# A change to a kernel

A Trainium2 kernel in Tile. Each change is traced through the code before it is run; then its result is given, and at the end why.

## The inputs

From the reference program:

~~~python
D_MODEL = 1024
BATCH = 1
SEQ = 2048
DEPTH = 1
CHUNK = 64
D_MIX = D_MODEL
D_SSM = D_MIX // 2
D_ATT = D_MIX - D_SSM
SSM_GROUP = 16
N_SSM_GROUPS = D_SSM // SSM_GROUP
SSM_STATE = 64
HEAD_DIM = 64
N_HEADS = D_ATT // HEAD_DIM
LEFT_CHUNKS = 8
BAND = (LEFT_CHUNKS + 1) * CHUNK
MAX_REL = 128
D_FF = -(-8 * D_MODEL // (3 * 256)) * 256
D_IN = D_SSM + 3 * D_ATT
EPS = 1e-6
DT_MIN = 1e-3
DT_MAX = 1e-1
kernel_name = "hymba_s5_chunked_attention_block"
_drawn_inputs = setup_inputs
def setup_inputs(seed: int = 0) -> dict:
    key = jax.random.key(seed)
    ks = jax.random.split(key, 24)
    f32 = jnp.float32
    L, G, P, H = DEPTH, N_SSM_GROUPS, SSM_STATE, SSM_GROUP
    def nrm(k, shape, scale):
        return jax.random.normal(k, shape, f32) * scale
    def gain(k, n):
        return 1.0 + 0.05 * jax.random.normal(k, (L, n), f32)
    lam_re = -0.5 + 0.01 * jax.random.normal(ks[3], (L, G, P), f32)
    lam_im = math.pi * jnp.arange(P, dtype=f32)[None, None, :] + 0.01 * jax.random.normal(ks[4], (L, G, P), f32)
    log_dt = jax.random.uniform(ks[5], (L, G), f32, math.log(DT_MIN), math.log(DT_MAX))
    return {
        "x": jax.random.normal(ks[0], (BATCH, SEQ, D_MODEL), f32),
        "norm_mix_g": gain(ks[1], D_MODEL),
        "w_in": nrm(ks[2], (L, D_MODEL, D_IN), D_MODEL ** -0.5),
        "ssm_lam_re": lam_re,
        "ssm_lam_im": lam_im,
        "ssm_log_dt": log_dt,
        "ssm_b_re": nrm(ks[6], (L, G, P, H), (2.0 * H) ** -0.5),
        "ssm_b_im": nrm(ks[7], (L, G, P, H), (2.0 * H) ** -0.5),
        "ssm_c_re": nrm(ks[8], (L, G, H, P), (2.0 * P) ** -0.5),
        "ssm_c_im": nrm(ks[9], (L, G, H, P), (2.0 * P) ** -0.5),
        "ssm_d": nrm(ks[10], (L, G, H), 1.0),
        "ssm_w_glu": nrm(ks[11], (L, D_SSM, D_SSM), D_SSM ** -0.5),
        "ssm_b_glu": nrm(ks[12], (L, D_SSM), 0.02),
        "attn_rel_bias": nrm(ks[13], (L, N_HEADS, 2 * MAX_REL + 1), 0.5),
        "norm_ssm_out_g": gain(ks[14], D_SSM),
        "norm_att_out_g": gain(ks[15], D_ATT),
        "w_out": nrm(ks[16], (L, D_MIX, D_MODEL), D_MIX ** -0.5),
        "norm_ffn_g": gain(ks[17], D_MODEL),
        "w_gate": nrm(ks[18], (L, D_MODEL, D_FF), D_MODEL ** -0.5),
        "w_up": nrm(ks[19], (L, D_MODEL, D_FF), D_MODEL ** -0.5),
        "w_down": nrm(ks[20], (L, D_FF, D_MODEL), D_FF ** -0.5),
        "norm_final_g": 1.0 + 0.05 * jax.random.normal(ks[21], (D_MODEL,), f32),
    }
def setup_inputs(seed=0):
    import zlib
    import numpy as np
    out = dict(_drawn_inputs(seed))
    spreads = {}
    factors = {'ssm_lam_re': 200.0,
     'ssm_b_glu': 8.0,
     'ssm_lam_im': 35.184,
     'ssm_log_dt': 40.232,
     'ssm_b_re': 49.168,
     'ssm_b_im': 49.328,
     'ssm_c_re': 49.432,
     'ssm_c_im': 49.312}
    for name, (base, spread) in spreads.items():
        noise = np.random.default_rng([zlib.crc32(name.encode()), seed]).standard_normal(out[name].shape)
        drawn = base * np.exp(spread * noise) if base else spread * noise
        out[name] = __import__('jax').numpy.asarray(drawn.astype(out[name].dtype))
    for name, factor in factors.items():
        out[name] = (out[name] * factor).astype(out[name].dtype)
    return out
~~~

## The kernel

This version passes the check below.

~~~python
import math
from contextlib import ExitStack
import concourse.bass as bass
import concourse.tile as tile
from concourse import mybir
from concourse.masks import make_identity
F32 = mybir.dt.float32
F32R = mybir.dt.float32r
I32 = mybir.dt.int32
AF = mybir.ActivationFunctionType
ALU = mybir.AluOpType
AX = mybir.AxisListType
P = 128
SEQ, D = 2048, 1024
KT = D // P
DS = 512
NG, CH, NS = 32, 16, 64
NPR = NG // 2
L = 8
NC = SEQ // L
GB, GP = 4, 2
H, HD = 8, 64
SB = 512
NSB = SEQ // SB
FF = 2816
NF = FF // P
HALF = 1024
EPS = 1e-6
LAG = 1
HTS = 9.5, 7
SW = 15
CUT = -8, -1.5, 3.2, 8, 13.3, 18.6, 24
ORDER = "sfpt"
PINA = False
X1B = 6
MAGIC = 12582912.0
class Ordered:
    def __init__(self, tc):
        self.tc = tc
    def matmul(self, *a, **b):
        return self.tc.keep_in_program_order(self.tc.nc.tensor.matmul(*a, **b))
    def transpose(self, *a, **b):
        return self.tc.keep_in_program_order(self.tc.nc.tensor.transpose(*a, **b))
class K:
    def __init__(self, tc, io):
        self.tc, self.nc, self.io = tc, tc.nc, io
        self.n = 0
        self.te = Ordered(tc)
        self.ta = self.te if PINA else tc.nc.tensor
    def t(self, pool, tag, shape, dt=F32, **kw):
        self.n += 1
        return pool.tile(list(shape), dt, tag=tag, name=f"{tag}_{self.n}", **kw)
def f32(ap):
    return ap.bitcast(F32)
def newton(k, pool, ps, n, w):
    V = k.nc.vector
    v, f, y, o = (k.t(pool, t, [P, w]) for t in ("nv", "nf", "ny", "no"))
    V.tensor_scalar(v[:], ps, 1.0 / n, EPS, op0=ALU.mult, op1=ALU.add)
    V.tensor_copy(f[:], v[:].bitcast(I32))
    V.tensor_scalar(f[:], f[:], -0.5, 1597463007.0, op0=ALU.mult, op1=ALU.add)
    V.tensor_copy(y[:].bitcast(I32), f[:])
    V.tensor_scalar(v[:], v[:], -0.5, None, op0=ALU.mult)
    for a, b in ((y, o), (o, y), (y, o)):
        V.tensor_tensor(f[:], a[:], a[:], op=ALU.mult)
        V.tensor_tensor(f[:], f[:], v[:], op=ALU.mult)
        V.scalar_tensor_tensor(b[:], f[:], 1.5, a[:], op0=ALU.add, op1=ALU.mult)
    return o
def tok_sums(k, te, ps, c, sq):
    for i in range(4):
        te.matmul(ps[:, c + i : c + i + 1], sq[:, i * P : (i + 1) * P], k.ones[:], start=True, stop=True)
def spread(k, te, pb, o, c):
    for i in range(4):
        te.matmul(pb[:, i * P : (i + 1) * P], o[:, c + i : c + i + 1].to_broadcast([P, P]), k.ident[:], start=True, stop=True)
def rstd_steps(k, te, psum, pool, tag, sq, n, out):
    nt = out.shape[-1] // P
    ps = k.t(psum, *tag)
    for i in range(nt):
        te.matmul(ps[:, i : i + 1], sq[:, i * P : (i + 1) * P], k.ones[:], start=True, stop=True)
    o = newton(k, pool, ps[:, :nt], n, nt)
    yield
    pb = k.t(psum, *tag)
    for i in range(nt):
        te.matmul(pb[:, i * P : (i + 1) * P], o[:, i : i + 1].to_broadcast([P, P]), k.ident[:], start=True, stop=True)
    k.nc.scalar.copy(out, pb[:, : nt * P])
    yield
def mm3(te, out, whi, wlo, xhi, xlo, first, last):
    te.matmul(out, whi, xhi, start=first, stop=False)
    te.matmul(out, whi, xlo, start=False, stop=False)
    te.matmul(out, wlo, xhi, start=False, stop=last)
def split(k, hi, lo, raw, lo_eng=None):
    nc = k.nc
    nc.scalar.copy(hi, raw)
    (lo_eng or nc.gpsimd).tensor_tensor(lo, raw, f32(hi), op=ALU.subtract)
def ssm_prologue(k, ident, psum, S):
    tc, nc, io = k.tc, k.nc, k.io
    V = nc.vector
    with tc.tile_pool(name="pro", bufs=1) as p:
        p2 = p
        lr, li, ld = (k.t(p, n, [P, NPR]) for n in ("lr", "li", "ld"))
        nc.sync.dma_start(lr[:], io["lam_re"])
        nc.sync.dma_start(li[:], io["lam_im"])
        nc.sync.dma_start(ld[:], io["log_dt"])
        br, bi, cr, ci = (k.t(p, n, [P, NPR, CH]) for n in ("br", "bi", "cr", "ci"))
        nc.sync.dma_start(br[:], io["b_re"])
        nc.sync.dma_start(bi[:], io["b_im"])
        nc.sync.dma_start(cr[:], io["c_re"])
        nc.sync.dma_start(ci[:], io["c_im"])
        ddt = k.t(p, "ddt", [CH, NG])
        nc.sync.dma_start(ddt[:], io["ssm_d"])
        cnt = [0]
        def sm(dt=F32):
            cnt[0] += 1
            return k.t(p, f"s{cnt[0]}", [P, NPR], dt)
        def ts(in0, s1, s2=None, op0=ALU.mult, op1=ALU.add):
            o = sm()
            if s2 is None:
                V.tensor_scalar(o[:], in0[:], s1, None, op0=op0)
            else:
                V.tensor_scalar(o[:], in0[:], s1, s2, op0=op0, op1=op1)
            return o
        def tt(a, b, op):
            o = sm()
            V.tensor_tensor(o[:], a[:], b[:], op=op)
            return o
        def stt(a, s, b, op0, op1):
            o = sm()
            V.scalar_tensor_tensor(o[:], a[:], s, b[:], op0=op0, op1=op1)
            return o
        def rnd(a, s):
            m = ts(a, s, MAGIC, ALU.mult, ALU.add)
            return ts(m, MAGIC, None, ALU.subtract)
        def poly(r, cs):
            o = ts(r, cs[0], cs[1])
            for c in cs[2:]:
                o = tt(o, r, ALU.mult)
                o = ts(o, c, None, ALU.add)
            return o
        def pow2(kk):
            f = ts(kk, 127.0, 8388608.0, ALU.add, ALU.mult)
            i = sm(I32)
            V.tensor_copy(i[:], f[:])
            return i
        def exp_(x):
            x = ts(x, -104.0, 89.0, ALU.max, ALU.min)
            kk = rnd(x, 1.4426950408889634)
            r = stt(kk, -0.693359375, x, ALU.mult, ALU.add)
            r = stt(kk, 2.12194440e-4, r, ALU.mult, ALU.add)
            e = poly(r, [1 / 5040, 1 / 720, 1 / 120, 1 / 24, 1 / 6, 0.5, 1.0, 1.0])
            k1 = ts(kk, -100.0, 100.0, ALU.max, ALU.min)
            k2 = tt(kk, k1, ALU.subtract)
            a, b = pow2(k1), pow2(k2)
            o = sm()
            V.tensor_tensor(o[:], e[:], f32(a[:]), op=ALU.mult)
            o2 = sm()
            V.tensor_tensor(o2[:], o[:], f32(b[:]), op=ALU.mult)
            return o2
        dt = exp_(ld)
        zr, zi = tt(lr, dt, ALU.mult), tt(li, dt, ALU.mult)
        er = exp_(zr)
        kk = rnd(zi, 2.0 / math.pi)
        r = stt(kk, -1.5703125, zi, ALU.mult, ALU.add)
        r = stt(kk, -4.837512969970703125e-4, r, ALU.mult, ALU.add)
        r = stt(kk, -7.54978995489188216e-8, r, ALU.mult, ALU.add)
        r2 = tt(r, r, ALU.mult)
        sp = poly(r2, [2.7557319e-6, -1.9841270e-4, 8.3333333e-3, -1.6666667e-1])
        sp = tt(sp, r2, ALU.mult)
        sn = stt(sp, 1.0, r, ALU.mult, ALU.mult)
        sn = tt(sn, r, ALU.add)
        cp = poly(r2, [-2.7557319e-7, 2.4801587e-5, -1.3888889e-3, 4.1666667e-2])
        cp = tt(cp, r2, ALU.mult)
        cp = tt(cp, r2, ALU.mult)
        cs = stt(r2, -0.5, cp, ALU.mult, ALU.add)
        cs = ts(cs, 1.0, None, ALU.add)
        k4 = rnd(kk, 0.25)
        m = stt(k4, -4.0, kk, ALU.mult, ALU.add)
        m2 = tt(m, m, ALU.mult)
        cm = ts(m2, -1.0, 7.0, ALU.mult, ALU.add)
        cm = tt(cm, m2, ALU.mult)
        cm = ts(cm, -1.0 / 6.0, 1.0, ALU.mult, ALU.add)
        sm_ = ts(m2, -1.0, 4.0, ALU.mult, ALU.add)
        sm_ = tt(sm_, m, ALU.mult)
        sm_ = ts(sm_, 1.0 / 3.0, None, ALU.mult)
        cosv = tt(tt(cs, cm, ALU.mult), tt(sn, sm_, ALU.mult), ALU.subtract)
        sinv = tt(tt(sn, cm, ALU.mult), tt(cs, sm_, ALU.mult), ALU.add)
        ar, ai = tt(er, cosv, ALU.mult), tt(er, sinv, ALU.mult)
        den = tt(tt(lr, lr, ALU.mult), tt(li, li, ALU.mult), ALU.add)
        rden = sm()
        V.reciprocal(rden[:], den[:])
        a1 = ts(ar, 1.0, None, ALU.subtract)
        fr = tt(tt(tt(a1, lr, ALU.mult), tt(ai, li, ALU.mult), ALU.add), rden, ALU.mult)
        fi = tt(tt(tt(ai, lr, ALU.mult), tt(a1, li, ALU.mult), ALU.subtract), rden, ALU.mult)
        def cmul(our, oui, xr, xi, yr, yi, shape, eng=V, neg_im=False):
            t1, t2 = k.t(p2, "cm1", [P, 1152], bufs=2), k.t(p2, "cm2", [P, 1152], bufs=2)
            n = 1
            for s in shape:
                n *= s
            def v(tl):
                a = tl[:, :n]
                if len(shape) == 3:
                    return a.rearrange("p (a b c) -> p a b c", a=shape[0], b=shape[1])
                return a.rearrange("p (a b) -> p a b", a=shape[0])
            eng.tensor_tensor(v(t1), xr, yr, op=ALU.mult)
            eng.tensor_tensor(v(t2), xi, yi, op=ALU.mult)
            eng.tensor_tensor(our, v(t1), v(t2), op=ALU.subtract)
            t3, t4 = k.t(p2, "cm1", [P, 1152], bufs=2), k.t(p2, "cm2", [P, 1152], bufs=2)
            eng.tensor_tensor(v(t3), xr, yi, op=ALU.mult)
            eng.tensor_tensor(v(t4), xi, yr, op=ALU.mult)
            eng.tensor_tensor(oui, v(t3), v(t4), op=ALU.add)
        bbr, bbi = k.t(p, "bbr", [P, NPR, CH]), k.t(p, "bbi", [P, NPR, CH])
        def bc(a, n):
            return a.unsqueeze(2).to_broadcast([P, NPR, n])
        cmul(bbr[:], bbi[:], bc(fr[:], CH), bc(fi[:], CH), br[:], bi[:], [NPR, CH])
        pr, pi = k.t(p, "pr", [P, NPR, 9]), k.t(p, "pi", [P, NPR, 9])
        V.memset(pr[:, :, 0:1], 1.0)
        V.memset(pi[:, :, 0:1], 0.0)
        V.tensor_copy(pr[:, :, 1:2], ar[:].unsqueeze(2))
        V.tensor_copy(pi[:, :, 1:2], ai[:].unsqueeze(2))
        def extend(tr, ti, base, n):
            def b(a):
                return a[:, :, base : base + 1].to_broadcast([P, NPR, n])
            o = 1 if tr.shape[2] == 9 else 0
            cmul(tr[:, :, base + 1 : base + 1 + n], ti[:, :, base + 1 : base + 1 + n],
                 tr[:, :, o : o + n], ti[:, :, o : o + n], b(tr), b(ti), [NPR, n])
        extend(pr, pi, 1, 1)
        extend(pr, pi, 2, 2)
        extend(pr, pi, 4, 4)
        prr, pir = k.t(p, "prr", [P, NPR, L]), k.t(p, "pir", [P, NPR, L])
        for e in range(L):
            V.tensor_copy(prr[:, :, e : e + 1], pr[:, :, L - 1 - e : L - e])
            V.tensor_copy(pir[:, :, e : e + 1], pi[:, :, L - 1 - e : L - e])
        a8 = S["a8"]
        V.tensor_copy(a8[:, 0, :, 0:1], pr[:, :, 8:9])
        V.tensor_copy(a8[:, 1, :, 0:1], pi[:, :, 8:9])
        for b_ in (0, 1, 3, 7):
            extend(a8[:, 0], a8[:, 1], b_, b_ + 1)
        for nm, s in (("sw1", 0), ("sw16", 15)):
            V.tensor_scalar(S[nm][:, 0, :], a8[:, 1, :, s], -1.0, None, op0=ALU.mult)
            V.tensor_copy(S[nm][:, 1, :], a8[:, 1, :, s])
        def pw(t_, a, b):
            return t_[:, :, a:b].unsqueeze(3).to_broadcast([P, NPR, b - a, CH])
        def ch(t_, n):
            return t_[:].unsqueeze(2).to_broadcast([P, NPR, n, CH])
        vr, vi = k.t(p, "wv0", [P, NPR, 9, CH]), k.t(p, "wv1", [P, NPR, 9, CH])
        for a, b in ((0, 4), (4, 8), (8, 9)):
            cmul(vr[:, :, a:b], vi[:, :, a:b], pw(pr, a, b), pw(pi, a, b), ch(cr, b - a), ch(ci, b - a), [NPR, b - a, CH])
        V.tensor_scalar(vi[:], vi[:], -1.0, None, op0=ALU.mult)
        for g2 in range(2):
            rows = slice(g2 * NS, (g2 + 1) * NS)
            for c, vt in ((0, vr), (1, vi)):
                nc.sync.dma_start(
                    S["v"][:, g2, c].rearrange("q n m -> n q m"), vt[rows].rearrange("n q k c -> n q (k c)"))
            for c, bt in ((0, bbr), (1, bbi)):
                nc.sync.dma_start(S["bb"][:, g2, c].rearrange("q n m -> n q m"), bt[rows])
        wt = [k.t(p, f"wv{i}", [P, NPR, L, CH]) for i in range(2)]
        for a, b in ((0, 4), (4, 8)):
            cmul(wt[0][:, :, a:b], wt[1][:, :, a:b], pw(prr, a, b), pw(pir, a, b), ch(bbr, b - a), ch(bbi, b - a), [NPR, b - a, CH])
        for b_ in range(4):
            bst = k.t(p2, "bst", [P, 8, 2, NS])
            for q in range(4):
                ps = k.t(psum, "pp", [P, 2, P])
                for c in range(2):
                    nc.tensor.transpose(ps[:, c, :], wt[c][:, 4 * b_ + q].rearrange("p j c -> p (j c)"), ident[:])
                for c in range(2):
                    nc.scalar.copy(bst[:, 2 * q : 2 * q + 2, c, :], ps[:, c, :].rearrange("p (g n) -> p g n", g=2))
            nc.sync.dma_start(S["bst"][b_], bst[:].rearrange("p g c n -> p (g c n)"))
        bb = k.t(p, "bbg", [P, NG, CH])
        nc.sync.dma_start(bb[:], S["bb"].rearrange("q g c n m -> (c n) (q g) m"))
        dm = k.t(p, "dm", [CH, NG, CH])
        V.tensor_tensor(dm[:], ident[:CH, :CH].unsqueeze(1).to_broadcast([CH, NG, CH]),
                        ddt[:].unsqueeze(2).to_broadcast([CH, NG, CH]), op=ALU.mult)
        for b_ in range(4):
            gs = slice(8 * b_, 8 * b_ + 8)
            vg = k.t(p2, "vg", [P, 8, 9 * CH])
            nc.sync.dma_start(vg[:], S["v"].rearrange("q g c n m -> (c n) (q g) m")[:, gs])
            kt = k.t(p2, "kt", [CH, 8, 2, P])
            nc.gpsimd.memset(kt[:, :, 0, :], 0.0)
            for g0 in (0, 4):
                ps = k.t(psum, "pp", [P, 4, P])
                for g in range(4):
                    nc.tensor.matmul(ps[:CH, g, :], bb[:, 8 * b_ + g0 + g, :], vg[:, g0 + g, : 8 * CH], start=True, stop=True)
                nc.scalar.copy(kt[:, g0 : g0 + 4, 1, :], ps[:CH])
            V.tensor_tensor(kt[:, :, 1, :CH], kt[:, :, 1, :CH], dm[:, gs], op=ALU.add)
            nc.sync.dma_start(S["kt"][:, gs].rearrange("c g m -> c (g m)"), kt[:].rearrange("c g a m -> c (g a m)"))
def u_phase(k, ident, S):
    tc, nc, io = k.tc, k.nc, k.io
    with ExitStack() as cx:
        p1 = cx.enter_context(tc.tile_pool(name="u1", bufs=1))
        p2 = cx.enter_context(tc.tile_pool(name="u2", bufs=2))
        p3 = cx.enter_context(tc.tile_pool(name="u3", bufs=4))
        psum = cx.enter_context(tc.tile_pool(name="ups", bufs=6, space=bass.MemoryType.PSUM))
        psum2 = cx.enter_context(tc.tile_pool(name="ups2", bufs=2, space=bass.MemoryType.PSUM))
        wh, wl = k.t(p1, "wuh", [P, KT, DS], F32R), k.t(p1, "wul", [P, KT, DS], F32R)
        rsn = S["rsn"][:].rearrange("p (c j) -> p j c", j=L)
        te = k.te
        X, ST = {}, {}
        def prep(b, each=None):
            acc = k.t(p2, "acc", [P, 512])
            X[b] = []
            for q in range(KT):
                if b == 0:
                    raw = k.t(p2, "raw", [P, DS])
                    nc.sync.dma_start(raw[:], io["w_in"][q * P : (q + 1) * P, :DS])
                    nc.scalar.activation(wh[:, q, :], raw[:], AF.Copy, scale=k.gm[:, q : q + 1])
                    nc.vector.scalar_tensor_tensor(wl[:, q, :], raw[:], k.gm[:, q : q + 1], f32(wh[:, q, :]),
                                                   op0=ALU.mult, op1=ALU.subtract)
                xt = k.t(p3, "xt", [P, 512])
                nc.sync.dma_start(xt[:], io["xp"][q * P : (q + 1) * P, 2 * b : 2 * b + 2, :].rearrange("p j c -> p (j c)"))
                hi, lo = k.t(p2, f"hi{q}", [P, 512], F32R), k.t(p2, f"lo{q}", [P, 512], F32R)
                nc.scalar.copy(hi[:], xt[:])
                (nc.gpsimd if q % 2 else nc.vector).tensor_tensor(lo[:], xt[:], f32(hi[:]), op=ALU.subtract)
                X[b].append((hi, lo))
                sq = acc if q == 0 else k.t(p2, "sq", [P, 512])
                nc.scalar.activation(sq[:], xt[:], AF.Square)
                if q:
                    nc.gpsimd.tensor_tensor(acc[:], acc[:], sq[:], op=ALU.add)
                if each:
                    each(q)
            ST[b] = acc
        def mm(b, f, ps, q):
            fs = slice(f * P, (f + 1) * P)
            mm3(te, ps[:], wh[:, q, fs], wl[:, q, fs], X[b][q][0][:], X[b][q][1][:], q == 0, q == KT - 1)
        def sums(b):
            ps = k.t(psum, "ps", [P, 512])
            tok_sums(k, te, ps, 0, ST[b])
            ST[b] = newton(k, p2, ps[:, :4], D, 4)
        def spread_(b):
            ps = k.t(psum, "ps", [P, 512])
            spread(k, te, ps, ST[b], 0)
            nc.scalar.copy(rsn[:, 2 * b : 2 * b + 2, :], ps[:].rearrange("p (j c) -> p j c", j=2))
        def evac(b, f, ps):
            us = k.t(p2, "us", [P, 2, NC])
            nc.vector.tensor_tensor(us[:], ps[:].rearrange("p (j c) -> p j c", j=2), rsn[:, 2 * b : 2 * b + 2, :], op=ALU.mult)
            nc.sync.dma_start(S["u"][f * P : (f + 1) * P, 2 * b : 2 * b + 2, :], us[:])
        def group(b, f):
            ps = k.t(psum, "ps", [P, 512])
            for q in range(KT):
                mm(b, f, ps, q)
            return ps
        pss = [k.t(psum, "ps", [P, 512]) for _ in range(4)]
        def first(q):
            for f in range(4):
                mm(0, f, pss[f], q)
        prep(0, first)
        sums(0)
        for b in range(1, 4):
            prep(b)
            p0 = group(b, 0)
            if b == 1:
                spread_(0)
                for f in range(4):
                    evac(0, f, pss[f])
            sums(b)
            p1 = group(b, 1)
            spread_(b)
            evac(b, 0, p0)
            evac(b, 1, p1)
            for f in (2, 3):
                evac(b, f, group(b, f))
        ssm_prologue(k, ident, psum2, S)
def ssm_unit(k, p, psum, S, b, eng):
    nc = k.nc
    F = GB * CH
    U = k.t(p, "U", [P, GB, NC])
    for j in range(L):
        nc.sync.dma_start(U[j * CH : (j + 1) * CH], S["u"][b * F : (b + 1) * F, j, :].rearrange("(g c) t -> c g t", c=CH))
    gs = slice(GB * b, GB * b + GB)
    bst = k.t(p, "Bst", [P, GB, P])
    nc.sync.dma_start(bst[:].rearrange("p g m -> p (g m)"), S["bst"][b // 2][:, (b % 2) * GB * P : (b % 2 + 1) * GB * P])
    tm = k.t(p, "Tm", [P, GB, P])
    for i in range(L):
        nc.sync.dma_start(tm[i * CH : (i + 1) * CH], S["kt"][:, gs, P - CH * i : 2 * P - CH * i])
    vm = k.t(p, "Vm", [P, GB, P])
    nc.sync.dma_start(vm[:], S["v"].rearrange("q g c n m -> (c n) (q g) m")[:, gs, CH:])
    yield
    X = k.t(p, "X", [P, 2, GP, NC])
    for q in range(GP):
        ps = k.t(psum, "pj", [P, 2, NC], bufs=2)
        for g2 in range(2):
            k.ta.matmul(ps[:, g2, :], bst[:, 2 * q + g2, :], U[:, 2 * q + g2, :], start=True, stop=True)
        for g2 in range(2):
            for c in range(2):
                nc.scalar.copy(X[g2 * NS : (g2 + 1) * NS, c, q, :], ps[c * NS : (c + 1) * NS, g2, :])
        yield
    a8 = S["a8"]
    qs = slice(GP * b, GP * b + GP)
    X5 = X[:].rearrange("p r q (k s) -> p r q k s", s=16)
    def step(dst, src, ar, aw, n):
        t = k.t(p, "st1", [P, 2, GP, 16])
        t2 = k.t(p, "st2", [P, 2, GP, 16])
        eng.tensor_tensor(t[:, :, :, :n], src, ar, op=ALU.mult)
        eng.tensor_tensor(t2[:, :, :, :n], src[:, ::-1], aw, op=ALU.mult)
        eng.tensor_tensor(dst, dst, t[:, :, :, :n], op=ALU.add)
        eng.tensor_tensor(dst, dst, t2[:, :, :, :n], op=ALU.add)
    def cst(idx, sw, n):
        ar = a8[:, 0, qs, idx].unsqueeze(1).to_broadcast([P, 2, GP])
        ar = ar.unsqueeze(3).to_broadcast([P, 2, GP, n])
        aw = S[sw][:, :, qs].unsqueeze(3).to_broadcast([P, 2, GP, n])
        return ar, aw
    c1 = cst(0, "sw1", 16)
    for s in range(1, 16):
        step(X5[:, :, :, :, s], X5[:, :, :, :, s - 1], *c1, 16)
        yield
    c16 = cst(15, "sw16", 1)
    for kb in range(1, 16):
        step(X5[:, :, :, kb : kb + 1, 15], X5[:, :, :, kb - 1 : kb, 15], *c16, 1)
        yield
    for c in range(2):
        for e in range(2):
            t = k.t(p, "fx", [P, GP, 15, 15])
            E = X5[:, e, :, 0:15, 15].unsqueeze(3).to_broadcast([P, GP, 15, 15])
            pw = a8[:, c if e == 0 else 1 - c, qs, 0:15].unsqueeze(2).to_broadcast([P, GP, 15, 15])
            eng.tensor_tensor(t[:], E, pw, op=ALU.mult)
            eng.tensor_tensor(X5[:, c, :, 1:16, 0:15], X5[:, c, :, 1:16, 0:15], t[:],
                              op=ALU.subtract if e == 1 and c == 0 else ALU.add)
            yield
    XG = k.t(p, "XG", [P, GB, NC])
    XGv = XG[:].rearrange("p (q g) c -> p q g c", g=2)
    nc.gpsimd.memset(XG[:, :, 0:1], 0.0)
    for g2 in range(2):
        for c in range(2):
            nc.sync.dma_start(XGv[c * NS : (c + 1) * NS, :, g2, 1:], X[g2 * NS : (g2 + 1) * NS, c, :, : NC - 1])
    for _ in range(4):
        yield
    Y = k.t(p, "X", [P, GB, NC])
    for q in range(GP):
        ps = k.t(psum, "pj", [P, 2, NC], bufs=2)
        for g2 in range(2):
            g = 2 * q + g2
            k.ta.matmul(ps[:, g2, :], tm[:, g, :], U[:, g, :], start=True, stop=False)
            k.ta.matmul(ps[:, g2, :], vm[:, g, :], XG[:, g, :], start=False, stop=True)
        nc.scalar.copy(Y[:, 2 * q : 2 * q + 2, :], ps[:])
        if q == GP - 1:
            for j in range(L):
                nc.sync.dma_start(S["y"][b * F : (b + 1) * F, j, :].rearrange("(g c) t -> c g t", c=CH), Y[j * CH : (j + 1) * CH])
        yield
SSM_N = 1 + GP + 15 + 15 + 4 + 4 + GP
class Unit:
    def __init__(self, gen, n, s0, s1, pre=0):
        self.gen, self.n, self.s0, self.s1, self.pre, self.done = gen, n, s0, s1, pre, 0
    def advance(self, s):
        if s < self.s0 - self.pre:
            return
        want = 1
        if s >= self.s0:
            want += -(-(self.n - 1) * (s - self.s0 + 1) // (self.s1 - self.s0))
        if s >= self.s1 - 1:
            want = self.n + 1
        while self.done < want:
            self.done += 1
            if next(self.gen, self) is self:
                self.done = 1 << 30
def att_phase(k, ident, S):
    tc, nc, io = k.tc, k.nc, k.io
    with ExitStack() as cx:
        aw = cx.enter_context(tc.tile_pool(name="aw", bufs=1))
        aa = cx.enter_context(tc.tile_pool(name="aa", bufs=1))
        pv = cx.enter_context(tc.tile_pool(name="av", bufs=8))
        sp = cx.enter_context(tc.tile_pool(name="ssm", bufs=1))
        psum = cx.enter_context(tc.tile_pool(name="aps", bufs=1, space=bass.MemoryType.PSUM))
        psum2 = cx.enter_context(tc.tile_pool(name="aps2", bufs=2, space=bass.MemoryType.PSUM))
        hT, vts, qk = {}, {}, {}
        def load_w(src, f):
            raw = k.t(aw, "raw", [P, 1024], bufs=2)
            nc.sync.dma_start(raw[:].rearrange("p (q f) -> p q f", f=f), src.rearrange("(q p) f -> p q f", p=P))
            wh, wl = k.t(aw, "wh", [P, 1024], F32R, bufs=4), k.t(aw, "wl", [P, 1024], F32R, bufs=4)
            split(k, wh[:], wl[:], raw[:], k.wlo_eng)
            return wh, wl
        def hT_unit(sb):
            hT[sb] = hi, lo = [[k.t(aw, f"{n}{q}", [P, SB], F32R) for q in range(KT)] for n in ("hi", "lo")]
            ts = slice(sb * SB, (sb + 1) * SB)
            xts = []
            def load(q):
                xts.append(k.t(aw, "xt", [P, SB], bufs=3))
                nc.sync.dma_start(xts[q][:], io["xt"][q * P : (q + 1) * P, ts])
            for q in range(2):
                load(q)
            for q in range(KT):
                yield
                if q + 2 < KT:
                    load(q + 2)
                xt = xts[q]
                nc.vector.scalar_tensor_tensor(xt[:], xt[:], k.gm[:, q : q + 1], S["rsn"][:, ts], op0=ALU.mult, op1=ALU.mult)
                nc.scalar.copy(hi[q][:], xt[:])
                nc.gpsimd.tensor_tensor(lo[q][:], xt[:], f32(hi[q][:]), op=ALU.subtract)
            yield
        HT_N = 2 + KT
        def qk_unit(sb, pr):
            ws = [load_w(io["w_in"][:, c0 : c0 + P], P) for c0 in (DS + pr * P, 2 * DS + pr * P)]
            yield
            hi, lo = hT[sb]
            ts = [(k.t(aa, "q2h", [P, SB], F32R, bufs=3), k.t(aa, "q2l", [P, SB], F32R, bufs=3), k.t(aa, "k2", [P, 2 * SB], F32R, bufs=3)) for _ in range(2)]
            qk[sb, pr] = ts
            if sb > 0:
                for hh in range(2):
                    nc.sync.dma_start(f32(ts[hh][2][:, :SB]), S["k"][(sb - 1) % 2, 2 * pr + hh])
            for c in range(2):
                ps = k.t(psum, "pj", [P, 512], bufs=2)
                wh, wl = ws[c]
                for q in range(KT):
                    cs = slice(q * P, (q + 1) * P)
                    mm3(k.ta, ps[:], wh[:, cs], wl[:, cs], hi[q][:], lo[q][:], q == 0, q == KT - 1)
                    if q < KT - 1:
                        yield
                for hh in range(2):
                    q2h, q2l, k2 = ts[hh]
                    a = slice(hh * 64, hh * 64 + 64)
                    o = slice(64 - hh * 64, 128 - hh * 64)
                    if c == 0:
                        nc.scalar.activation(q2h[a, :], ps[a, :], AF.Copy, scale=-0.125)
                        nc.vector.scalar_tensor_tensor(q2l[a, :], ps[a, :], -0.125, f32(q2h[a, :]), op0=ALU.mult, op1=ALU.subtract)
                        nc.sync.dma_start(f32(q2h[o, :]), f32(q2h[a, :]))
                        nc.sync.dma_start(f32(q2l[o, :]), f32(q2l[a, :]))
                    else:
                        nc.scalar.copy(k2[a, SB:], ps[a, :])
                        nc.vector.tensor_tensor(k2[o, SB:], ps[a, :], f32(k2[a, SB:]), op=ALU.subtract)
                        if sb < NSB - 1:
                            nc.sync.dma_start(S["k"][sb % 2, 2 * pr + hh], f32(k2[:, SB:]))
                yield
        QK_N = 1 + 2 * KT
        def v_unit(sb, fh):
            for i in range(4):
                vts[4 * sb + i, fh] = k.t(pv, f"v{fh}", [P, H // 2, 2 * HD], F32R)
            c0 = 3 * DS + fh * 256
            ws = [load_w(io["w_in"][r * 512 : (r + 1) * 512, c0 : c0 + 256], 256) for r in range(2)]
            yield
            hi, lo = hT[sb]
            for i in range(4):
                ps = k.t(psum, "pj", [P, 256], bufs=2)
                ic = slice(i * P, (i + 1) * P)
                for q in range(KT):
                    cs = slice((q % 4) * 256, (q % 4 + 1) * 256)
                    wh, wl = (w[:, cs] for w in ws[q // 4])
                    k.ta.matmul(ps[:], hi[q][:, ic], wh, start=q == 0, stop=False)
                    k.ta.matmul(ps[:], hi[q][:, ic], wl, start=False, stop=False)
                    k.ta.matmul(ps[:], lo[q][:, ic], wh, start=False, stop=q == KT - 1)
                    if q % 2 and q < KT - 1:
                        yield
                vt = vts[4 * sb + i, fh]
                pv3 = ps[:].rearrange("p (h d) -> p h d", h=4)
                nc.scalar.copy(vt[:, :, :HD], pv3)
                nc.vector.tensor_tensor(vt[:, :, HD:], pv3, f32(vt[:, :, :HD]), op=ALU.subtract)
                yield
        V_N = 1 + 4 * 4
        class Head:
            pass
        def scores(st):
            sb, pr, hh, qp = st
            h = 2 * pr + hh
            if qp == 0:
                hd = st_head[sb, h] = Head()
                hd.nb = k.t(aa, "nb", [P, 640], bufs=2)
                nc.sync.dma_start(hd.nb[:], bass.AP(S["nb"].tensor, S["nb"].offset + h * 768 + 1, [[1, P], [1, 640]]))
                nc.gpsimd.memset(hd.nb[0:64, 0:64], 1e30)
                nc.gpsimd.memset(hd.nb[64:128, 576:640], 1e30)
                hd.s = {}
                hd.p = None
            hd = st_head[sb, h]
            q2h, q2l, k2 = qk[sb, pr][hh]
            k0 = max(qp, 4) if sb == 0 else qp
            nk = (qp + 5 - k0) * P
            half = nk // 2 if nk > 512 else nk
            nch = nk // half
            ps = k.t(psum2, "sc", [P, 2, 512])
            for c in range(nch):
                cols = slice(k0 * P + c * half, k0 * P + (c + 1) * half)
                for n, q2 in ((0, q2h), (1, q2l)):
                    k.ta.matmul(ps[:, c, :half], q2[:, qp * P : (qp + 1) * P], k2[:, cols], start=n == 0, stop=n == 1)
            s = k.t(aa, "s", [P, 640], bufs=4)
            mn, sm, rs = (k.t(aa, n, [P, 1], bufs=4) for n in ("mn", "sm", "rs"))
            nc.vector.tensor_tensor_reduce(
                s[:, :nk].rearrange("p (a b) -> p a b", a=nch), ps[:, :nch, :half],
                hd.nb[:, nk - 1 :: -1].rearrange("p (a b) -> p a b", a=nch), 1.0, 3e38, ALU.add, ALU.min, mn[:])
            nc.scalar.activation(s[:, :nk], s[:, :nk], AF.Exp, bias=mn[:], scale=-1.0, accum_out=sm[:])
            nc.vector.reciprocal(rs[:], sm[:])
            nc.gpsimd.tensor_scalar(s[:, :nk], s[:, :nk], rs[:], 1.0, op0=ALU.mult, op1=ALU.mult)
            hd.s[qp] = s, k0
        def transp(st):
            sb, pr, hh, qp = st
            hd = st_head[sb, 2 * pr + hh]
            if qp == 0:
                hd.p = k.t(aa, "pth", [P, 5, 4, P], F32R), k.t(aa, "ptl", [P, 5, 4, P], F32R)
            pth, ptl = hd.p
            s, k0 = hd.s.pop(qp)
            pt = k.t(psum, "pt", [P, 5, P], bufs=1)
            for kb in range(k0, qp + 5):
                k.ta.transpose(pt[:, kb % 5, :], s[:, (kb - k0) * P : (kb - k0 + 1) * P], ident[:])
            runs = [(0, 5)] if sb else ([(4, 5)] if qp == 0 else [(4, 5), (0, qp)])
            for a, b in runs:
                nc.scalar.copy(pth[:, a:b, qp, :], pt[:, a:b, :])
                nc.vector.tensor_tensor(ptl[:, a:b, qp, :], pt[:, a:b, :], f32(pth[:, a:b, qp, :]), op=ALU.subtract)
        def pv_head(st):
            sb, pr, hh, _ = st
            h = 2 * pr + hh
            pth, ptl = st_head[sb, h].p
            if hh == 0:
                yas[sb, pr] = k.t(aa, "ya", [P, SB])
            ya = yas[sb, pr]
            yp = k.t(psum, "pj", [P, 512], bufs=2)
            kbs = [4] + [kb for kb in (range(5, 8) if sb == 0 else (0, 1, 2, 3, 5, 6, 7))]
            for n, kb in enumerate(kbs):
                a, b = max(0, kb - 4), min(3, kb) + 1
                vt = vts[4 * (sb - 1) + kb, h // 4][:, h % 4, :]
                for m, px in ((0, pth), (1, ptl)):
                    k.ta.matmul(yp[:, a * P : b * P], vt, px[:, kb % 5, a:b, :].rearrange("p a b -> p (a b)"),
                                     start=n == 0 and m == 0, stop=n == len(kbs) - 1 and m == 1)
            yt = k.t(aa, "yt", [64, SB])
            nc.scalar.copy(yt[:], yp[64:128, :])
            nc.vector.tensor_tensor(ya[hh * 64 : hh * 64 + 64, :], yp[0:64, :], yt[:], op=ALU.add)
            if hh == 1:
                nc.sync.dma_start(S["ya"][sb, pr * P : (pr + 1) * P, :], ya[:])
        def after(s):
            if s >= LAG + 1 and steps[s - LAG - 1][3] == 3:
                pv_head(steps[s - LAG - 1])
            if LAG <= s < len(steps) + LAG:
                transp(steps[s - LAG])
        st_head, yas = {}, {}
        steps = [(sb, pr, hh, qp) for sb in range(NSB) for pr in range(4) for hh in range(2) for qp in range(4)]
        for g in hT_unit(0), qk_unit(0, 0):
            for _ in g:
                pass
        units = []
        for sb in range(NSB):
            g0 = sb * 32
            if sb > 0:
                units += [Unit(hT_unit(sb), HT_N, g0 - HTS[0], g0 - HTS[1], 2), Unit(qk_unit(sb, 0), QK_N, g0 + CUT[0], g0 + CUT[1], 3)]
            units += [Unit(v_unit(sb, 0), V_N, g0 + CUT[1], g0 + CUT[2], 2), Unit(qk_unit(sb, 1), QK_N, g0 + CUT[2], g0 + CUT[3], 2),
                      Unit(qk_unit(sb, 2), QK_N, g0 + CUT[3], g0 + CUT[4], 2), Unit(v_unit(sb, 1), V_N, g0 + CUT[4], g0 + CUT[5], 2),
                      Unit(qk_unit(sb, 3), QK_N, g0 + CUT[5], g0 + CUT[6], 2)]
        for b in range(NG // GB):
            units.append(Unit(ssm_unit(k, sp, psum, S, b, k.ssm_eng), SSM_N, 2 + SW * b, 2 + SW * (b + 1)))
        N = len(steps)
        for s in range(N + LAG + 1):
            for o in ORDER:
                if o == "s" and s < N:
                    scores(steps[s])
                elif o == "t" and LAG <= s < N + LAG:
                    transp(steps[s - LAG])
                elif o == "p" and s >= LAG + 1 and steps[s - LAG - 1][3] == 3:
                    pv_head(steps[s - LAG - 1])
                elif o == "f" and s < N:
                    for u in units:
                        u.advance(s)
def mix_phase(k, psum, S):
    tc, nc, io = k.tc, k.nc, k.io
    te = k.te
    with ExitStack() as cx:
        my = cx.enter_context(tc.tile_pool(name="my", bufs=1))
        mz = cx.enter_context(tc.tile_pool(name="mz", bufs=1))
        mx = cx.enter_context(tc.tile_pool(name="mx", bufs=1))
        gs, ga, bg = (k.t(mz, n, [P, 4]) for n in ("gs", "ga", "bg"))
        nc.sync.dma_start(gs[:], io["g_ssm"])
        nc.sync.dma_start(ga[:], io["g_att"])
        nc.sync.dma_start(bg[:], io["b_glu"])
        BIG = ("big", [P, 1024])
        W, Wg = {}, {}
        def load_wg():
            for q in range(4):
                wgh, wgl = Wg[q] = k.t(my, f"wgh{q}", [P, DS], F32R), k.t(my, f"wgl{q}", [P, DS], F32R)
                raw = k.t(mz, "sg", [P, DS], bufs=4)
                nc.sync.dma_start(raw[:], io["w_glu"][q * P : (q + 1) * P, :])
                split(k, wgh[:], wgl[:], raw[:], nc.vector)
        def load_wo():
            for n, q in enumerate((4, 5, 6, 7, 0, 1, 2, 3)):
                W[q] = k.t(mx, f"woh{q}", [P, D], F32R), k.t(mx, f"wol{q}", [P, D], F32R)
                raw = k.t(mx, "xt", [P, 1024], bufs=2)
                nc.sync.dma_start(raw[:], io["w_out"][q * P : (q + 1) * P, :])
                split(k, W[q][0][:], W[q][1][:], raw[:], nc.vector if n % 2 else nc.gpsimd)
        def squares(src):
            sq = k.t(mz, "sq", [P, SB], bufs=2)
            for f in range(4):
                if f == 0:
                    nc.scalar.activation(sq[:], src[f], AF.Square)
                else:
                    t = k.t(mz, "sg", [P, SB], bufs=4)
                    nc.scalar.activation(t[:], src[f], AF.Square)
                    nc.gpsimd.tensor_tensor(sq[:], sq[:], t[:], op=ALU.add)
            return sq
        class B:
            pass
        def load(sb):
            b = B()
            b.ya = [k.t(my, f"ya{f}", [P, SB], bufs=2) for f in range(4)]
            b.ys = [k.t(my, f"ys{f}", [P, SB], bufs=2) for f in range(4)]
            b.g = []
            for f in range(4):
                fs = slice(f * P, (f + 1) * P)
                yr = k.t(my, f"yr{f}", [P, L, 64])
                nc.sync.dma_start(yr[:], S["y"][fs, :, sb * 64 : (sb + 1) * 64])
                nc.sync.dma_start(b.ya[f][:], S["ya"][sb, fs])
                nc.scalar.activation(b.ys[f][:].rearrange("p (c j) -> p c j", j=L), yr[:].rearrange("p j c -> p c j"), AF.Gelu_apprx_tanh)
                gh, gl = k.t(my, f"gh{f}", [P, SB], F32R), k.t(my, f"gl{f}", [P, SB], F32R)
                split(k, gh[:], gl[:], b.ys[f][:], nc.vector)
                b.g.append((gh, gl))
            b.sqa = squares([y[:] for y in b.ya])
            return b
        def glu(b):
            for f in range(4):
                ps = k.t(psum, *BIG)
                cs = slice(f * P, (f + 1) * P)
                for q in range(4):
                    mm3(te, ps[:, :512], Wg[q][0][:, cs], Wg[q][1][:, cs], b.g[q][0][:], b.g[q][1][:], q == 0, q == 3)
                sg = k.t(mz, "sg", [P, SB], bufs=4)
                nc.scalar.activation(sg[:], ps[:, :512], AF.Sigmoid, bias=bg[:, f : f + 1])
                nc.vector.tensor_tensor(b.ys[f][:], b.ys[f][:], sg[:], op=ALU.mult)
            b.sqs = squares([y[:] for y in b.ys])
        def rstd1(b):
            ps = k.t(psum, *BIG)
            tok_sums(k, te, ps, 0, b.sqa)
            tok_sums(k, te, ps, 4, b.sqs)
            b.o = newton(k, mz, ps[:, :8], DS, 8)
        def rstd2(b):
            pb = k.t(psum, *BIG)
            for c in range(2):
                spread(k, te, pb[:, c * 512 : (c + 1) * 512], b.o, 4 * c)
            for c, (ys, g) in enumerate(((b.ya, ga), (b.ys, gs))):
                for f in range(4):
                    nc.vector.scalar_tensor_tensor(ys[f][:], ys[f][:], g[:, f : f + 1], pb[:, c * 512 : (c + 1) * 512],
                                                   op0=ALU.mult, op1=ALU.mult)
        def mixed(b):
            b.m = {}
            for n, (q, y) in enumerate(zip((4, 5, 6, 7, 0, 1, 2, 3), b.ya + b.ys)):
                mh, ml = b.m[q] = k.t(mx, f"mh{q}", [P, SB], F32R), k.t(mx, f"ml{q}", [P, SB], F32R)
                split(k, mh[:], ml[:], y[:], nc.gpsimd if n % 2 else nc.vector)
        def w_out(sb, b, i):
            ts = slice(sb * SB, (sb + 1) * SB)
            if i == 0:
                b.sa = k.t(k.mf, "sa", [P, SB])
            rows = slice(i * P, (i + 2) * P)
            xt = k.t(mx, "xt", [P, 1024], bufs=2)
            xv = xt[:].rearrange("p (q t) -> p q t", q=2)
            nc.sync.dma_start(xv, io["xt"][rows, ts].rearrange("(q p) t -> p q t", p=P))
            ps = k.t(psum, *BIG)
            for c in range(2):
                fc = slice((i + c) * P, (i + c + 1) * P)
                for n, q in enumerate((4, 5, 6, 7, 0, 1, 2, 3)):
                    mm3(te, ps[:, c * 512 : (c + 1) * 512], W[q][0][:, fc], W[q][1][:, fc], b.m[q][0][:], b.m[q][1][:], n == 0, n == 7)
            nc.vector.tensor_tensor(xt[:], xt[:], ps[:], op=ALU.add)
            nc.sync.dma_start(S["x1"][rows, ts].rearrange("(q p) t -> p q t", p=P), xv)
            if i == 0:
                nc.scalar.activation(b.sa[:], xt[:, :512], AF.Square)
                nc.scalar.activation(xt[:, 512:], xt[:, 512:], AF.Square)
            else:
                nc.scalar.activation(xt[:], xt[:], AF.Square)
                nc.gpsimd.tensor_tensor(b.sa[:], b.sa[:], xt[:, :512], op=ALU.add)
            nc.gpsimd.tensor_tensor(b.sa[:], b.sa[:], xt[:, 512:], op=ALU.add)
        load_wg()
        b = load(0)
        glu(b)
        load_wo()
        rstd1(b)
        nxt = load(1)
        glu(nxt)
        rstd2(b)
        xr = None
        for sb in range(NSB):
            mixed(b)
            for n in range(4):
                if n == 0 and 0 < sb < NSB - 1:
                    nxt = load(sb + 1)
                    glu(nxt)
                w_out(sb, b, 2 * n)
                if n in (0, 1) and xr:
                    next(xr)
                if n in (1, 2) and sb + 1 < NSB:
                    (rstd1, rstd2)[n - 1](nxt)
            xr = rstd_steps(k, te, psum, k.mf, BIG, b.sa[:], D, S["rsn"][:, sb * SB : (sb + 1) * SB])
            b = nxt
    return xr
def ffn_phase(k, psum, S, xr):
    tc, nc, io = k.tc, k.nc, k.io
    with ExitStack() as cx:
        fa = cx.enter_context(tc.tile_pool(name="fa", bufs=1))
        fb = cx.enter_context(tc.tile_pool(name="fb", bufs=1))
        rsn = S["rsn"]
        BIG = ("big", [P, 1024])
        def build(hf):
            hT = {}
            for c in range(2):
                ts = slice(hf * HALF + c * 512, hf * HALF + (c + 1) * 512)
                for q in range(KT):
                    hi, lo = k.t(fa, f"hi{q}_{c}", [P, 512], F32R), k.t(fa, f"lo{q}_{c}", [P, 512], F32R)
                    xt = k.t(fa, "x1", [P, 512], bufs=X1B)
                    nc.sync.dma_start(xt[:], S["x1"][q * P : (q + 1) * P, ts])
                    nc.vector.scalar_tensor_tensor(xt[:], xt[:], k.gf[:, q : q + 1], rsn[:, ts], op0=ALU.mult, op1=ALU.mult)
                    split(k, hi[:], lo[:], xt[:], nc.gpsimd if q % 2 else nc.vector)
                    hT[q, c] = hi, lo
            return hT
        def gate_up(f, hT):
            pss = []
            for w_ in (io["w_gate"], io["w_up"]):
                raw = k.t(fa, "raw", [P, 1024], bufs=2)
                nc.sync.dma_start(raw[:].rearrange("p (q f) -> p q f", f=P),
                                  w_[:, f * P : (f + 1) * P].rearrange("(q p) f -> p q f", p=P))
                wh, wl = k.t(fb, "wh", [P, 1024], F32R, bufs=2), k.t(fb, "wl", [P, 1024], F32R, bufs=2)
                split(k, wh[:], wl[:], raw[:])
                ps = k.t(psum, *BIG)
                for c in range(2):
                    for q in range(KT):
                        cs = slice(q * P, (q + 1) * P)
                        hi, lo = hT[q, c]
                        mm3(k.te, ps[:, c * 512 : (c + 1) * 512], wh[:, cs], wl[:, cs], hi[:], lo[:], q == 0, q == KT - 1)
                pss.append(ps)
            sg = k.t(fb, "sg", [P, HALF], bufs=2)
            nc.scalar.activation(sg[:], pss[0][:], AF.Silu)
            nc.vector.tensor_tensor(sg[:], sg[:], pss[1][:], op=ALU.mult)
            hh, hl = k.t(fb, "hh", [P, HALF], F32R, bufs=3), k.t(fb, "hl", [P, HALF], F32R, bufs=3)
            split(k, hh[:], hl[:], sg[:], nc.vector)
            return hh, hl
        def load_d(f):
            raw = k.t(fb, "rawd", [P, 1024], bufs=2)
            nc.sync.dma_start(raw[:], io["w_down"][f * P : (f + 1) * P, :])
            dh, dl = k.t(fb, "dh", [P, 1024], F32R, bufs=2), k.t(fb, "dl", [P, 1024], F32R, bufs=2)
            split(k, dh[:], dl[:], raw[:])
            return dh, dl
        def down(hs, ds, tiles, acc, t0=0, tn=HALF):
            pss = [k.t(psum, *BIG) for _ in tiles]
            for n, ((hh, hl), (dh, dl)) in enumerate(zip(hs, ds)):
                for i, ps in zip(tiles, pss):
                    ic = slice(i * P, (i + 1) * P)
                    for c in range(t0, t0 + tn, 512):
                        e = min(512, tn)
                        tc_ = slice(c, c + e)
                        o = ps[:, c % 1024 : c % 1024 + e]
                        mm3(k.te, o, dh[:, ic], dl[:, ic], hh[:, tc_], hl[:, tc_], n == 0, n == len(hs) - 1)
            ts = slice(t0, t0 + tn)
            for i, ps in zip(tiles, pss):
                nc.vector.tensor_tensor(acc[i][:, ts], acc[i][:, ts], ps[:, ts], op=ALU.add)
        def finish(hf, acc, t0, tn):
            ts = slice(t0, t0 + tn)
            sa, rs = k.t(fb, "sa", [P, 512], bufs=2), k.t(fb, "rs", [P, 512])
            for i in range(KT):
                if i == 0:
                    nc.scalar.activation(sa[:, :tn], acc[i][:, ts], AF.Square)
                else:
                    t = k.t(fb, "sg", [P, HALF], bufs=2)
                    nc.scalar.activation(t[:, :tn], acc[i][:, ts], AF.Square)
                    nc.vector.tensor_tensor(sa[:, :tn], sa[:, :tn], t[:, :tn], op=ALU.add)
            yield
            r = rstd_steps(k, k.te, psum, fb, BIG, sa, D, rs[:, :tn])
            next(r)
            yield
            next(r)
            for i in range(KT):
                nc.vector.scalar_tensor_tensor(acc[i][:, ts], acc[i][:, ts], k.go[:, i : i + 1], rs[:, :tn], op0=ALU.mult, op1=ALU.mult)
                nc.sync.dma_start(io["out"][i * P : (i + 1) * P, hf * HALF + t0 : hf * HALF + t0 + tn], acc[i][:, ts])
            yield
        hT = build(0)
        fin = [xr]
        for hf in range(2):
            hs, ds, acc = [], [], []
            for f in range(NF):
                hs.append(gate_up(f, hT))
                if f < 2:
                    for g in fin:
                        next(g)
                if f == 1:
                    for i in range(KT):
                        a = k.t(fb, f"acc{i}", [P, HALF])
                        nc.sync.dma_start(a[:], S["x1"][i * P : (i + 1) * P, hf * HALF : (hf + 1) * HALF])
                        acc.append(a)
                if f >= 2 and f % 2 == 0:
                    for i in range(KT):
                        down(hs[f - 2 : f], ds[f - 2 : f], [i], acc)
                ds.append(load_d(f))
            if hf == 0:
                hT = build(1)
                for i in (0, 4):
                    down(hs[-2:], ds[-2:], range(i, i + 4), acc)
                fin = [finish(hf, acc, t, 512) for t in (0, 512)]
                for g in fin:
                    next(g)
            else:
                done = None
                for t0 in (0, 512):
                    for i in (0, 4):
                        down(hs[-2:], ds[-2:], range(i, i + 4), acc, t0, 512)
                        if done:
                            next(done)
                    done = finish(hf, acc, t0, 512)
                    next(done)
                for _ in done:
                    pass
def block_kernel(tc, io, phases="pusamf"):
    nc = tc.nc
    k = K(tc, io)
    k.ssm_eng, k.wlo_eng = nc.vector, nc.gpsimd
    with ExitStack() as cx:
        dram = cx.enter_context(tc.tile_pool(name="dram", bufs=1, space=bass.MemoryType.DRAM))
        cp = cx.enter_context(tc.tile_pool(name="const", bufs=1))
        def pp():
            return tc.tile_pool(name="psum", bufs=4, space=bass.MemoryType.PSUM)
        S = {
            "u": k.t(dram, "u", [DS, L, NC]), "y": k.t(dram, "y", [DS, L, NC]),
            "ya": k.t(dram, "ya_s", [NSB, DS, SB]), "x1": k.t(dram, "x1", [D, SEQ]),
            "k": k.t(dram, "ks", [2, H, P, SB]), "nb": k.t(dram, "nbs", [H, 768]),
            "bst": k.t(dram, "bsts", [4, P, 8 * P]), "v": k.t(dram, "vs", [NPR, 2, 2, NS, 9 * CH]),
            "bb": k.t(dram, "bbs", [NPR, 2, 2, NS, CH]), "kt": k.t(dram, "kts", [CH, NG, 2 * P]),
        }
        k.names = {n: a.tensor.name for n, a in S.items()}
        S["a8"] = k.t(cp, "a8", [P, 2, NPR, 16])
        S["sw1"], S["sw16"] = k.t(cp, "sw1", [P, 2, NPR]), k.t(cp, "sw16", [P, 2, NPR])
        ident = k.t(cp, "ident", [P, P])
        make_identity(nc, ident)
        k.ident = ident
        k.ones = k.t(cp, "ones", [P, 1])
        nc.vector.memset(k.ones[:], 1.0)
        k.gm, k.gf, k.go = (k.t(cp, n, [P, KT]) for n in ("g_mix", "g_ffn", "g_final"))
        for n, g in (("g_mix", k.gm), ("g_ffn", k.gf), ("g_final", k.go)):
            nc.sync.dma_start(g[:], io[n])
        S["rsn"] = k.t(cp, "rsn", [P, SEQ])
        with tc.tile_pool(name="nbp", bufs=1) as p:
            nbt = k.t(p, "nbt", [H, 768])
            nc.sync.dma_start(nbt[:], io["rel_bias"])
            nc.vector.tensor_scalar(nbt[:], nbt[:], -1.0, None, op0=ALU.mult)
            nc.sync.dma_start(S["nb"][:], nbt[:])
        u_phase(k, ident, S)
        att_phase(k, ident, S)
        with pp() as psum, tc.tile_pool(name="mf", bufs=1) as mf:
            k.mf = mf
            xr = mix_phase(k, psum, S)
            ffn_phase(k, psum, S, xr)
    return k
def layout(inputs):
    import numpy as np
    a = {n: np.ascontiguousarray(v) for n, v in inputs.items()}
    def pairs(v):
        return np.ascontiguousarray(v.reshape(NPR, 2, NS, -1).transpose(1, 2, 0, 3).reshape(P, NPR, -1))
    def cols(v):
        return np.ascontiguousarray(v.reshape(-1, P).T)
    r = {
        "xt": a["x"][0].T, "xp": a["x"][0].reshape(NC, L, D).transpose(2, 1, 0), "w_in": a["w_in"][0], "w_glu": a["ssm_w_glu"][0], "w_out": a["w_out"][0],
        "w_gate": a["w_gate"][0], "w_up": a["w_up"][0], "w_down": a["w_down"][0],
        "g_mix": cols(a["norm_mix_g"][0]), "g_ffn": cols(a["norm_ffn_g"][0]), "g_final": cols(a["norm_final_g"]),
        "g_ssm": cols(a["norm_ssm_out_g"][0]), "g_att": cols(a["norm_att_out_g"][0]), "b_glu": cols(a["ssm_b_glu"][0]),
        "lam_re": pairs(a["ssm_lam_re"][0])[:, :, 0], "lam_im": pairs(a["ssm_lam_im"][0])[:, :, 0],
        "log_dt": pairs(np.repeat(a["ssm_log_dt"][0][:, None], NS, 1))[:, :, 0],
        "b_re": pairs(a["ssm_b_re"][0]), "b_im": pairs(a["ssm_b_im"][0]),
        "c_re": pairs(a["ssm_c_re"][0].transpose(0, 2, 1)), "c_im": pairs(a["ssm_c_im"][0].transpose(0, 2, 1)),
        "ssm_d": a["ssm_d"][0].T,
        "rel_bias": np.pad(a["attn_rel_bias"][0][:, ::-1], ((0, 0), (0, 511)), mode="edge"),
    }
    return {n: np.ascontiguousarray(v) for n, v in r.items()}
def kernel(**inputs):
    import numpy as np
    import concourse.bacc as bacc
    from concourse.bass_utils import run_bass_kernel_spmd
    nc = bacc.Bacc("TRN2", target_bir_lowering=False, num_devices=1)
    arrays, io = {}, {}
    for name, a in layout(inputs).items():
        arrays[f"in_{name}"] = a
        io[name] = nc.dram_tensor(f"in_{name}", a.shape, mybir.dt.from_np(a.dtype), kind="ExternalInput").ap()
    io["out"] = nc.dram_tensor("out", (D, SEQ), F32, kind="ExternalOutput").ap()
    with tile.TileContext(nc) as tc:
        block_kernel(tc, io)
    r = run_bass_kernel_spmd(nc, [arrays], core_ids=[0])
    return np.ascontiguousarray(r.results[0]["out"].T)[None]
~~~

## The check

Each version is built for the chip and then run in the instruction-level simulator with its race detector on. The run must end, and the outputs must be finite and agree with the reference within bounds. A version can fail by a data race, a semaphore race, a deadlock, NaN or inf, wrong values, a read of memory that it has not written, or a refusal by the build. The simulator fills memory that was never written with NaN and refuses most reads of bytes that still belong to an earlier tile. Tile gives a tile its slot at its first write; tiles of one tag take their slots in the order in which the code first writes them, while other ready work may be reordered; a deadlock over slots is found when the kernel is built.

## Change 1, to the kernel above

~~~diff
--- before.py
+++ after.py
@@ -31,7 +31,7 @@
 SW = 15
 CUT = -8, -1.5, 3.2, 8, 13.3, 18.6, 24
 ORDER = "sfpt"
-PINA = False
+PINA = True
 X1B = 6
 MAGIC = 12582912.0
 class Ordered:
~~~

### Trace

1. The diff has one hunk: `PINA = False` becomes `PINA = True`. In `K.__init__`, `self.ta = self.te if PINA else tc.nc.tensor` now yields `Ordered`. Every `k.ta.matmul` and `k.ta.transpose` of `att_phase` and `ssm_unit` passes through `keep_in_program_order`. The PSUM tags reached are `pj` (2 buffers), `pt` (1) and `sc` (2). No shape, index or pool size changes.

2. Operands are unchanged, so legality, space and values are untouched. What changes is that a TensorE instruction of this phase may no longer overtake an earlier one waiting for a slot. Question: does any such instruction wait for a slot whose release needs a later TensorE instruction?

3. `wh`/`wl`, 4 buffers. Each unit takes two, at its `pre` step. `qk_unit(sb,0)` loads at relative step -11 beside the two of the previous `qk_unit(.,3)`. `v_unit(sb,0)` loads at -3 beside two. Later pairs load at 2, 6, 12 and 17, with at most one older unit alive. Four suffice.

4. `hi{q}`/`lo{q}`, 1 buffer. `qk_unit(sb-1,3)` has s1 = g0-8, so it ends at s = g0-9. `hT_unit(sb)` starts real work at g0-9 and stands later in `units`. All readers of the old tiles precede the new writes, so this closes.

5. `v0`/`v1`, 8 buffers. `v_unit(sb,1)` writes from g0+14; the old readers are `pv_head` calls up to g0+1. Closed.

6. `q2h`/`q2l`, 3 buffers, two tiles per pair, both first written in the evacuation of c = 0. Scores of pair 1 use hh 0 at relative steps 8 to 11 and hh 1 at 12 to 15. `qk_unit(sb,2)` has s0 = 8, s1 = 13.3, n = 17. Its want is 1+ceil(16*1/5.3) = 5 at s = 8, then 8 at s = 9, then 11 at s = 10. Call 1 is the load and calls 2 to 9 are q = 0 to 7, so call 9, which evacuates c = 0, falls at s = 10. Pair 1 hh 0, pair 1 hh 1 and the new hh 0 fill three slots. The new hh 1 needs pair 1 hh 0 released, whose last reader is the `scores` matmul of step 11. Thus the c = 0 `pj` tile cannot be fully read before step 11.

7. Calls 10 and 11, also at s = 10, start the c = 1 tile: `ps = k.t(psum, "pj", [P, 512], bufs=2)` with q = 0 and 1. That takes the second `pj` slot, and its accumulation ends only at s = 12. So both `pj` slots are held from here to `scores` of step 11. Question: does another `pj` user fall in between?

8. `pv_head` runs where `steps[s - LAG - 1][3] == 3`, hence s mod 4 = 1: 9 and 13, not 10. The transposes use `pt`. That leaves `ssm_unit`. Its units have s0 = 2+15b, s1 = 17+15b, n = 43. At s0 want is 4, giving projections at 2, 17, 32, 47, 62, 77, 92, 107. At s0+13 want is 1+ceil(39.2) = 41. At s0+14 the unit is finished, so calls 42 and 43, the two Y matmul groups, fall at 16, 31, 46, 61, 76, 91, 106, 121.

9. Relative step 10 is s = 10, 42, 74 and 106. Unit b = 6 finishes at s = 106 = 96+10. It comes after the chain units in `units`, so at s = 106 the TensorE order is: `qk_unit(3,2)` c = 0 last q, c = 1 q = 0 and 1, then `k.ta.matmul(ps[:, g2, :], tm[:, g, :], U[:, g, :], ...)` into a third `pj` tile, then transposes, then `scores` of step 107.

10. Following the cycle: the Y matmul waits for a `pj` slot. The c = 1 tile needs TensorE work coming later. The c = 0 tile needs the q2h evacuation of hh 1, which waits for pair 1 hh 0, which waits for the `scores` matmul of step 107. That matmul is now held behind the Y matmul. Before the change it could run ahead and break the wait.

11. Other windows: `qk_unit(sb,0)` evacuates c = 0 at -6 with hh 0 read until -5, but no third `pj` user falls there. `qk_unit(sb,3)` evacuates at 20, after hh 0 ended at 19. `qk_unit(sb,1)` evacuates from 4 on, after hh 0 ended at 3. These close even with any free slot being usable.

12. Weighing: no order is removed, so races and wrong values gain no footing. The circular slot wait at s = 106 follows from counts fixed in the code and holds on every schedule that respects the pinned order. The forecast is a deadlock, most likely found when the kernel is built.

Verdict before the run: it deadlocks (chance of passing: 5 in 100).

### Result

The version deadlocked.

~~~text
DeadlockException: Deadlock detected!
Tile XG_2340_9288 (needed by I-9289, InstMemset from kernel.py::418) is waiting for a slot of tag 'XG' of pool 'ssm' (bufs=1); all of that tag's slots are held by XG_2125_8358.
Tile U_2152_8507 (needed by I-8508, InstDMACopy from kernel.py::365) is waiting for a slot of tag 'U' of pool 'ssm' (bufs=1); all of that tag's slots are held by U_1924_7544.
Tile Tm_2154_8518 (needed by I-8519, InstDMACopy from kernel.py::371) is waiting for a slot of tag 'Tm' of pool 'ssm' (bufs=1); all of that tag's slots are held by Tm_1926_7555.
Tile Vm_2155_8527 (needed by I-8528, InstDMACopy from kernel.py::373) is waiting for a slot of tag 'Vm' of pool 'ssm' (bufs=1); all of that tag's slots are held by Vm_1927_7564.
Tile k2_2121_8336 (needed by I-8338, InstDMACopy from kernel.py::495) is waiting for a slot of tag 'k2' of pool 'aa' (bufs=3); all of that tag's slots are held by k2_2054_8080, k2_2057_8083, k2_2118_8333.
Tile nb_2227_8825 (needed by I-8826, InstDMACopy from kernel.py::552) is waiting for a slot of tag 'nb' of pool 'aa' (bufs=2); all of that tag's slots are held by nb_2110_8314, nb_2162_8558.
Tile pj_2144_8457 (needed by I-8458, InstMatmult from kernel.py::41) is waiting for a slot of tag 'pj' of pool 'aps' (bufs=2); all of that tag's slots are held by pj_2122_8339, pj_2142_8449.
Tile wh_2250_8928 (needed by I-8930, InstTensorCopy from kernel.py::92) is waiting for a slot of tag 'wh' of pool 'aw' (bufs=4); all of that tag's slots are held by wh_2091_8238, wh_2173_8594, wh_2176_8600, wh_2247_8922.
Tile q2h_2119_8334 (needed by I-8445, InstActivation from kernel.py::509) is waiting for a slot of tag 'q2h' of pool 'aa' (bufs=3); all of that tag's slots are held by q2h_2052_8078, q2h_2055_8081, q2h_2116_8331.
If the tiles on a line above must be live at the same time, raise bufs= for their tag or give some of them another tag.
  line 953, in kernel: with tile.TileContext(nc) as tc:
~~~

## Trying a fix

Step 10 of the trace found this cycle: `pj_2144` is the Y tile of its step 9, `pj_2122` and `pj_2142` the c = 0 and c = 1 tiles, and `q2h_2119` the new hh 1 tile, waiting on `q2h_2052`. The Y matmuls must follow `scores` of step 107.

~~~diff
--- before.py
+++ after.py
@@ -628,5 +628,5 @@
                       Unit(qk_unit(sb, 3), QK_N, g0 + CUT[5], g0 + CUT[6], 2)]
         for b in range(NG // GB):
-            units.append(Unit(ssm_unit(k, sp, psum, S, b, k.ssm_eng), SSM_N, 2 + SW * b, 2 + SW * (b + 1)))
+            units.append(Unit(ssm_unit(k, sp, psum, S, b, k.ssm_eng), SSM_N, 3 + SW * b, 3 + SW * (b + 1)))
         N = len(steps)
         for s in range(N + LAG + 1):
~~~

Y groups move to steps 17, 32, 47, 62, 77, 92, 107 and 122; at 107 `scores` is emitted first. Projections fall at 3, 18 and so on to 108. None meets relative step 10; only 122 meets relative step 26, where no next `qk_unit(sb,0)` exists. The last unit still ends before 128. No tile grows and `PINA = True` stays. The remaining risk is another slot cycle from pinning that the first hid. Chance of passing: 88 in 100.

The patched version passed the check.

The pass confirms that moving every `ssm_unit` one step later breaks the cycle, though the patched version was not run on a chip. "The Y matmuls must follow" is too strong: issued before the c = 1 tile takes the second `pj` slot, they would avoid this cycle too. A separate PSUM tag would find no bank free, since `pj`, `pt` and `sc` take 2, 2 and 4 of the eight. The patch cures the fault with `PINA = True` kept. It gives up the earlier `ssm_unit` start and leaves the shared `pj` and the window at relative step 10.

## Why change 1 failed

A TensorE instruction pinned by `keep_in_program_order` may wait for a slot only if at least one slot of that tag can be released with no pinned TensorE instruction behind it. The rule comes from the pinned order together with the slot counts. The same lines stand in the passing kernel, where the unpinned `scores` matmul may be scheduled before the Y matmul.

On a chip. The build stops while the instructions are being ordered, so no program exists and nothing reaches a chip.

The trace in hindsight. Steps 6 to 10 decided it, and the printed ids match their cycle. The recounts hold for 17 calls with wants of 5, 8 and 11 at relative steps 8, 9 and 10, and for 43 calls of `ssm_unit`, finishing at s = 106.

Step 11 is false in "evacuates from 4 on". For `qk_unit(sb,1)` the want is 1+ceil(16*1.8/4.8) = 7 at relative step 4 and 11 at step 5. Call 9, the evacuation, therefore falls at 5. Its closure stands, since pair 0 head 0 ended at 3.

Step 5 names `v0`/`v1` but times only `v1`. The result settles the doubt in step 12 over where the deadlock is found. The patched version shows that one step decides the case: at s = 107 `scores` is issued before the Y matmuls.

To carry over. When a change pins TensorE instructions to program order, check whether any of them waits for a slot whose release needs a later pinned one. A shared PSUM tag is one place to look: a tile's evacuation may wait on an operand slot that only a later TensorE instruction releases, while another user of the tag is issued in between and finds no slot free.
